# Transformer layer with gated FFNs, four-branch recurrent mixer and gated projection

A Trainium2 kernel in Tile, and a series of changes to it. Each change is traced through the code, then its result is given.

The kernel carries 256 tokens as two tiles of 128 rows through a gated FFN, a mixer with four branches, a second FFN and a gated projection, each followed by a residual add and a layer norm. Weight blocks are queued in `self.wq`; `pump` loads them by DMA and splits each into a high and a low float32r part, and `mm3` forms each product from three matmuls accumulated in a PSUM bank. Most large SBUF tiles share the tag "s" of pool `S` with `NSLOT` slots, PSUM tiles share eight banks in `P`, and small scratch lies in `W` and `C`. Generators advanced by `tick` interleave layer norms and branch work with the matmul stream. The semaphores between engines come from the tracked reads and writes of each tile, and a tile's slot is reused only after all its accessors are done.

## The inputs

The reference program's inputs, by name, type and shape:

~~~text
x: float32 [1, 256, 2048]
p: float32 [1, 1, 256, 256]
ln_g: float32 [1, 4, 2048]
ln_b: float32 [1, 4, 2048]
ffn_wi: float32 [1, 2, 2048, 11264]
ffn_wo: float32 [1, 2, 5632, 2048]
mix_w_in: float32 [1, 2048, 5640]
mix_w_out: float32 [1, 2048, 2048]
gdn_conv_w: float32 [1, 4, 1536]
gdn_A_log: float32 [1, 4]
gdn_dt_bias: float32 [1, 4]
gdn_norm_g: float32 [1, 128]
hgrn_lb_logits: float32 [1, 512]
hgrn_norm_g: float32 [1, 128]
s5_lam_re: float32 [1, 32, 64]
s5_lam_im: float32 [1, 32, 64]
s5_log_dt: float32 [1, 32]
s5_B_re: float32 [1, 32, 64, 16]
s5_B_im: float32 [1, 32, 64, 16]
s5_C_re: float32 [1, 32, 16, 64]
s5_C_im: float32 [1, 32, 16, 64]
s5_D: float32 [1, 512]
s5_glu_w: float32 [1, 512, 512]
s5_glu_b: float32 [1, 512]
lru_conv_w: float32 [1, 4, 512]
lru_conv_b: float32 [1, 512]
lru_wa: float32 [1, 8, 64, 64]
lru_ba: float32 [1, 512]
lru_wx: float32 [1, 8, 64, 64]
lru_bx: float32 [1, 512]
lru_param: float32 [1, 512]
branch_norm_g: float32 [1, 2, 512]
ple_w: float32 [1, 256, 2048]
ple_gate_w: float32 [1, 2048, 2048]
~~~

## The kernel

This version passes the check below. Parts that the changes do not touch are left out, as marked.

~~~python
import math
from contextlib import ExitStack
import concourse.bass as bass
import concourse.tile as tile
from concourse import mybir
from concourse._compat import with_exitstack
F32 = mybir.dt.float32
F32R = mybir.dt.float32r
AF = mybir.ActivationFunctionType
ALU = mybir.AluOpType
PSUM = bass.MemoryType.PSUM
D = 2048
KD = 16
DFF = 5632
NJ = 11
KF = 44
ALPHA = 2.0 ** 0.25
LN_EPS = 1e-5
RMS_EPS = 1e-6
NSLOT = 50
class Engine:
    def __init__(self, plan, name, eng):
        self.plan, self.name, self.eng = plan, name, eng
    def __getattr__(self, op):
        f = getattr(self.eng, op)
        if op == "dma_start":
            return f
        def call(*p, **kw):
            self.plan.note(self.name, op, kw.get("out", p[0] if p else None), kw)
            return f(*p, **kw)
        return call
class Plan:
    LAG = 200.0
    def __init__(self, nc):
        self.clk = {"PE": 0.0, "DVE": 0.0, "ACT": 0.0, "POOL": 0.0}
        self.chain = self.table = None
        self.tensor, self.vector = Engine(self, "PE", nc.tensor), Engine(self, "DVE", nc.vector)
        self.scalar, self.gpsimd = Engine(self, "ACT", nc.scalar), Engine(self, "POOL", nc.gpsimd)
        self.sync = nc.sync
    def cost(self, e, op, out, kw):
        n = 1
# ... lines 42 to 58 left out
    def note(self, e, op, out, kw):
        clk = self.clk
        c = self.cost(e, op, out, kw)
        if self.chain is None:
            clk[e] = clk[e] + c if e == "PE" else max(clk[e], clk["PE"] - 4000.0) + c
        else:
            clk[e] = max(clk[e], self.chain) + c
            self.chain = clk[e] + (0.0 if e == "PE" else self.LAG)
class Build:
    def __init__(self, ctx, tc, a, out):
        self.ctx, self.tc, self.nc, self.a, self.out = ctx, tc, Plan(tc.nc), a, out
        self.split_at = {}
        self.timed, self.ready, self.flag_at = [], {}, {}
        self.S = ctx.enter_context(tc.tile_pool(name="S", bufs=NSLOT))
        self.P = ctx.enter_context(tc.tile_pool(name="P", bufs=8, space=PSUM))
        self.C = ctx.enter_context(tc.tile_pool(name="C", bufs=1))
        self.W = ctx.enter_context(tc.tile_pool(name="W", bufs=2))
        self.uid = 0
        self.bg = []
        self.wq = []
        self.pd = self.ps = self.pg = 0
        self.cap = 1 << 30
        self.budget(3, 3)
        self.raw = {}
        self.hilo = {}
        self.flags = set()
        self.cnt = {}
        self.side = {}
        self.done = []
    def nm(self, s):
        self.uid += 1
        return f"{s}{self.uid}"
    def slot(self, shape, dt=F32, name="s"):
        n = 1
        for d in shape:
            n *= d
        t = self.S.tile([128, 1024], dt, tag="s", name=self.nm(name))
        v = t[:, :n]
        if len(shape) == 2:
            v = v.rearrange("p (a b) -> p a b", a=shape[0])
        elif len(shape) == 3:
            v = v.rearrange("p (a b c) -> p a b c", a=shape[0], b=shape[1])
        return v
    def bank(self, shape=(512,), name="ps"):
        t = self.P.tile([128, 512], F32, tag="p", name=self.nm(name))
        n = 1
        for d in shape:
            n *= d
        v = t[:, :n]
        if len(shape) == 2:
            v = v.rearrange("p (a b) -> p a b", a=shape[0])
        return v
    def work(self, n, tag, dt=F32, bufs=None):
        return self.W.tile([128, n], dt, tag=tag, name=self.nm(tag), bufs=bufs)
    def t2(self, a=0):
        t = self.slot((512,), F32, "t2")
        return t.rearrange("p (a b) -> p a b", a=a) if a else t
    def flag(self, key, after=None):
        p = self.nc
        self.flags.add(key)
        self.flag_at[key] = (max(p.clk.values()) if p.chain is None else p.chain) if after is None else p.clk["PE"] + after
    def wait(self, *keys):
        while not all(k in self.flags and self.flag_at[k] <= self.nc.clk["PE"] for k in keys):
            yield
    def spawn(self, g):
        self.timed.append(g)
        self.ready[id(g)] = self.nc.clk["PE"] if self.nc.chain is None else self.nc.chain
    def steps(self):
# ... lines 127 to 148 left out
    def y_done(self, key):
        self.cnt[key] = self.cnt.get(key, 0) + 1
    def tick(self, part=None):
        for g in list(self.bg):
            if part is not None and self.side.setdefault(id(g), len(self.side) % 2) != part:
                continue
            try:
                next(g)
            except StopIteration:
                self.bg.remove(g)
                self.done.append(g)
        return self.steps()
    def idle_tick(self):
        if not self.tick():
            self.nc.clk["PE"] += 100.0
    def drain(self):
        while self.bg or self.timed:
            self.idle_tick()
    def budget(self, split, raw):
        self.n_split, self.n_raw = split, raw
    def load_w(self, n):
        for _ in range(n):
            src = self.wq[self.pd]
            t = self.slot((1024,), F32, "wr")
            dst = t.rearrange("p (a b) -> p a b", a=2) if len(src.shape) == 3 else t
            self.nc.sync.dma_start(out=dst, in_=src)
            self.raw[self.pd] = t
            self.pd += 1
    def pump(self):
# ... lines 178 to 180 left out
        ed = min(max(self.pg + self.n_split, min(self.cap, n)) + self.n_raw, n) if self.cap < n else min(self.pg + self.n_split + self.n_raw, n)
        while self.pd < ed or self.ps < es:
            if self.pd < ed:
                self.load_w(1)
            if self.ps < min(es, self.pd):
                r = self.raw.pop(self.ps)
                hi = self.slot((1024,), F32R, "wh")
                lo = self.slot((1024,), F32R, "wl")
                nc.scalar.copy(out=hi, in_=r)
                nc.vector.tensor_tensor(out=lo, in0=r, in1=hi.bitcast(F32), op=ALU.subtract)
                self.hilo[self.ps] = (hi, lo)
                self.split_at[self.ps] = self.nc.clk["DVE"] + self.nc.LAG
                self.ps += 1
    def get(self):
        i = self.pg
        self.pg += 1
        self.pump()
        self.nc.clk["PE"] = max(self.nc.clk["PE"], self.split_at.pop(i, 0.0))
        return self.hilo.pop(i)
    def mm3(self, ps, xhi, xlo, whi, wlo, first, last):
        mm = self.nc.tensor.matmul
        mm(ps, lhsT=xhi, rhs=whi, start=first, stop=False)
        mm(ps, lhsT=xhi, rhs=wlo, start=False, stop=False)
        mm(ps, lhsT=xlo, rhs=whi, start=False, stop=last)
    def setup(self):
        nc, C = self.nc, self.C
        self.ident = C.tile([128, 128], F32, name="ident")
        self.nhalf = C.tile([128, 1], F32, name="nhalf")
        nc.vector.memset(self.nhalf, -0.5)
        warm = C.tile([128, 1], F32, name="warm")
        self.act(warm, self.nhalf, AF.Silu)
        z = self.slot((384,), F32, "z0")
        nc.vector.memset(z, 0.0)
        ps = self.bank((256,), "z")
        for i in range(4):
            nc.tensor.matmul(ps, lhsT=z[:, 0:128], rhs=z[:, 128:384], start=True, stop=True)
    def load_gb(self, i):
        g = [self.slot((1024,), F32, "g") for _ in range(2)]
        b = [self.slot((1024,), F32, "b") for _ in range(2)]
        for h in range(2):
            for t, s in ((g[h], self.a["ln_g"]), (b[h], self.a["ln_b"])):
                self.nc.scalar.dma_start(out=t, in_=s[0, i:i + 1, h * 1024:(h + 1) * 1024].partition_broadcast(128))
        return g, b
    def xpart(self, T, n):
        return self.x[T][n // 2][:, (n % 2) * 512:(n % 2) * 512 + 512]
    def evac(self, T, n, ps, st):
        nc = self.nc
        xs = self.xpart(T, n)
        nc.vector.scalar_tensor_tensor(out=xs, in0=xs, scalar=ALPHA, in1=ps, op0=ALU.mult, op1=ALU.add)
        nc.vector.bn_stats(out=st[:, n * 6:n * 6 + 6], in_=xs)
    def ln_gen(self, T, st, gb, last=False, late=False):
        nc = self.nc
        mv = self.work(2, "mv")
        nc.vector.bn_aggr(out=mv, in_=st)
        rs = self.work(2, "rs")
        nc.vector.tensor_scalar(out=rs[:, 0:1], in0=mv[:, 1:2], scalar1=LN_EPS, scalar2=None, op0=ALU.add)
        nc.gpsimd.tensor_tensor(out=rs[:, 1:2], in0=rs[:, 0:1], in1=self.nhalf, op=ALU.pow)
        if last and T == 0:
            ng = self.work(1, "ng")
            nc.vector.tensor_scalar(out=ng, in0=mv[:, 0:1], scalar1=-1.0, scalar2=None, op0=ALU.mult)
        g, b = gb
        def sl(t, n):
            return t[n // 2][:, (n % 2) * 512:(n % 2) * 512 + 512]
        def center(n):
            xs = self.xpart(T, n)
            nc.vector.scalar_tensor_tensor(out=xs, in0=xs, scalar=mv[:, 0:1], in1=sl(g, n), op0=ALU.subtract, op1=ALU.mult)
        def scale(n):
            xs = self.xpart(T, n)
            nc.vector.scalar_tensor_tensor(out=xs, in0=xs, scalar=rs[:, 1:2], in1=sl(b, n), op0=ALU.mult, op1=ALU.add)
        def store(n, eng):
            eng.dma_start(out=self.out[0, T * 128:(T + 1) * 128, n * 512:(n + 1) * 512], in_=self.xpart(T, n))
        if last and T == 0:
            nm = self.work(1, "nm")
            nc.gpsimd.tensor_tensor(out=nm, in0=ng, in1=rs[:, 1:2], op=ALU.mult)
            yield
            yield
            for n in range(4):
                xs = self.xpart(T, n)
                to = self.bank() if n == 1 else xs
                nc.scalar.activation(out=to, in_=xs, func=AF.Identity, scale=rs[:, 1:2], bias=nm)
                if n == 1:
                    yield
                    nc.vector.tensor_tensor(out=to, in0=to, in1=sl(g, n), op=ALU.mult)
                    nc.vector.tensor_tensor(out=xs, in0=to, in1=sl(b, n), op=ALU.add)
                else:
                    nc.gpsimd.tensor_tensor(out=xs, in0=xs, in1=sl(g, n), op=ALU.mult)
                    nc.gpsimd.tensor_tensor(out=xs, in0=xs, in1=sl(b, n), op=ALU.add)
                store(n, nc.sync)
                yield
            return
        if last:
            z = self.slot((384,), F32, "z0")
            nc.vector.memset(z, 0.0)
            ps = [self.bank() for _ in range(3)]
            for n in range(3):
                nc.tensor.matmul(ps[n], lhsT=self.ident, rhs=sl(b, n), start=True, stop=False)
            pz = self.bank((256,), "z")
            for i in range(6):
                nc.tensor.matmul(pz, lhsT=z[:, 0:128], rhs=z[:, 128:384], start=True, stop=True)
            center(0)
            dg = self.slot((128,), F32, "dg")
            self.ts(dg, self.ident, rs[:, 1:2], None, ALU.mult, ALU.bypass)
            for n in range(3):
                if n:
                    center(n)
                nc.tensor.matmul(ps[n], lhsT=dg, rhs=self.xpart(T, n), start=False, stop=True)
                nc.scalar.copy(out=self.xpart(T, n), in_=ps[n])
                store(n, nc.sync)
            center(3)
            scale(3)
            store(3, nc.scalar)
            return
        center(0)
        center(1)
        scale(0)
        scale(1)
        if T:
            for n in (2, 3):
                center(n)
                scale(n)
        for _ in range(3):
            yield
        for n in range(4):
            self.xt_piece(T, n)
            if T == 0 and n < 2:
                center(n + 2)
                scale(n + 2)
            for _ in range((2, 1)[T]):
                yield
        if T:
            self.lift()
    def lift(self, n=None):
        self.cap = self.cap + n if n else 1 << 30
        self.pump()
    def new_xt(self, pairs=False):
        self.pairs = pairs
        self.xh, self.xl, self.xp = [], [], []
    def more_xt(self):
        self.xh.append(self.slot((4, 256), F32R, "xh"))
        self.xl.append(self.slot((4, 256), F32R, "xl"))
    def xt_piece(self, T, n):
        nc = self.nc
        xs = self.xpart(T, n)
        ps = self.bank((4, 128), "xtp")
        for c in range(4):
            nc.tensor.transpose(ps[:, c], xs[:, c * 128:(c + 1) * 128], self.ident)
        if self.pairs:
            s = slice(T * 128, (T + 1) * 128)
# ... lines 329 to 334 left out
        if T == 0:
            self.more_xt()
        hi = self.xh[n][:, :, T * 128:(T + 1) * 128]
        nc.scalar.copy(out=hi, in_=ps)
        nc.vector.tensor_tensor(out=self.xl[n][:, :, T * 128:(T + 1) * 128], in0=ps, in1=hi.bitcast(F32), op=ALU.subtract)
    def xT(self, T, k):
        s = slice(T * 128, (T + 1) * 128)
        if self.pairs:
            t = self.xp[k // 2][:, k % 2]
            return t[:, 0, s], t[:, 1, s]
        return self.xh[k // 4][:, k % 4, s], self.xl[k // 4][:, k % 4, s]
    def hT(self, T, k):
        s = slice(T * 128, (T + 1) * 128)
        return self.hh[k // 4][:, k % 4, s], self.hl[k // 4][:, k % 4, s]
    def q_ffn(self, i):
        wi = self.a["ffn_wi"][0, i].rearrange("k (g f) -> k g f", g=2)
        for j in range(NJ):
            for k in range(KD):
                self.wq.append(wi[k * 128:(k + 1) * 128, :, j * 512:(j + 1) * 512])
        self.q_down(self.a["ffn_wo"][0, i], KF, 4)
    def q_down(self, w, K, last):
        order = [(k, h) for k in range(K - last) for h in range(2)] + [(k, h) for h in range(2) for k in range(K - last, K)]
        for k, h in order:
            self.wq.append(w[k * 128:(k + 1) * 128, h * 1024:(h + 1) * 1024])
    def groups(self, n, first, last=()):
        rest = n - sum(first) - sum(last)
        return list(first) + [1] * rest + list(last)
    def ffn(self, i, lead):
        nc = self.nc
        self.hh, self.hl = [], []
        def h_gen(j, T, pg, pu):
            sil = self.t2()
            nc.scalar.activation(out=sil, in_=pg, func=AF.Silu)
# ... lines 368 to 417 left out
        self.down(KF, self.hT, [2], [4], i * 2)
    def down(self, K, lhs, first, last, li, final=False, evac=None):
        gs = self.groups(K, first, last)
        ps = [None, None]
        st = [self.work(24, "st") for _ in range(2)]
        k0 = 0
        gb = None
        for gi, gn in enumerate(gs):
            end = k0 + gn == K
            if gi == max(len(gs) - 10, 0):
                gb = self.load_gb(li)
                self.budget(*((6, 2) if final else (7, 3)))
                if li == 0:
                    self.beta_dec()
            if gi == len(gs) - 6 and not final:
                self.budget(9, 2)
            if gi == len(gs) - 3 and not final:
                self.budget(14, 1)
            if end:
                self.drain()
                if not final:
                    self.cap = self.pg + 14
                    self.budget(6, 2)
                    self.new_xt(li == 0)
            wt = []
            for T in range(2):
                if k0 == 0:
                    if T:
                        self.drain() if K == KF else None
                    ps[T] = [self.bank() for _ in range(4)]
                if not end:
                    for kk in range(gn):
                        if T == 0:
                            wt += [self.get(), self.get()]
                        xhi, xlo = lhs(T, k0 + kk)
                        for n in range(4):
                            whi, wlo = wt[2 * kk + n // 2]
                            s = slice((n % 2) * 512, (n % 2) * 512 + 512)
                            self.mm3(ps[T][n], xhi, xlo, whi[:, s], wlo[:, s], k0 + kk == 0, False)
                        self.tick()
                else:
                    for n in range(4):
                        for kk in range(gn):
                            if T == 0 and n % 2 == 0:
                                wt.append(self.get())
                            xhi, xlo = lhs(T, k0 + kk)
                            whi, wlo = wt[kk + gn * (n // 2)]
                            s = slice((n % 2) * 512, (n % 2) * 512 + 512)
                            self.mm3(ps[T][n], xhi, xlo, whi[:, s], wlo[:, s], k0 + kk == 0, kk == gn - 1)
                            if kk == 1:
                                self.tick()
                        (evac or self.evac)(T, n, ps[T][n], st[T])
                        self.tick()
                    self.bg.append(self.ln_gen(T, st[T], gb, final, li == 2))
                    self.tick()
            k0 += gn
    def small(self, shape, name="m"):
        n = 1
        for d in shape:
            n *= d
        t = self.C.tile([128, n], F32, name=self.nm(name))
        if len(shape) == 2:
            t = t.rearrange("p (a b) -> p a b", a=shape[0])
        return t
    def tt(self, out, a, b, op, eng=None):
        (eng or self.nc.vector).tensor_tensor(out=out, in0=a, in1=b, op=op)
    def mul(self, out, a, b, eng=None):
        self.tt(out, a, b, ALU.mult, eng)
    def add(self, out, a, b, eng=None):
        self.tt(out, a, b, ALU.add, eng)
    def sub(self, out, a, b, eng=None):
        self.tt(out, a, b, ALU.subtract, eng)
    def ts(self, out, a, s1, s2, op0, op1):
        self.nc.vector.tensor_scalar(out=out, in0=a, scalar1=s1, scalar2=s2, op0=op0, op1=op1)
    def stt(self, out, a, s, b, op0, op1):
        self.nc.vector.scalar_tensor_tensor(out=out, in0=a, scalar=s, in1=b, op0=op0, op1=op1)
    def act(self, out, a, f, **kw):
        self.nc.scalar.activation(out=out, in_=a, func=f, **kw)
    def load_xt(self):
        nc = self.nc
        self.new_xt()
        for _ in range(4):
            self.more_xt()
        src = self.a["xT"].rearrange("(n c p) t -> p n c t", n=4, p=128)
        def ld(raw, n, c):
            nc.sync.dma_start(out=raw[:, c], in_=src[:, n, c])
        def split(raw, n, c):
            self.split_to(raw[:, c], self.xh[n][:, c], self.xl[n][:, c])
        raw = [self.slot((4, 256), F32, "xr") for _ in range(4)]
        ld(raw[0], 0, slice(0, 1))
        for k in range(1, KD + 1):
            if k > 3:
                self.load_w(1)
            else:
                t = self.slot((1024,), F32, "wr")
                for h in range(2):
                    nc.sync.dma_start(out=t[:, h * 512:h * 512 + 512], in_=self.wq[k - 1][:, h])
                self.raw[k - 1] = t
                self.pd = k
            if k < 4:
                ld(raw[0], 0, slice(k, k + 1))
            elif k % 2 == 0 and k < KD:
                ld(raw[k // 4], k // 4, slice(k % 4, k % 4 + 2))
            if k == 8:
                break
        self.xraw = (ld, split, raw)
        split(raw[0], 0, slice(0, 1))
        self.split_halves()
    def split_halves(self):
        nc = self.nc
        t = self.raw.pop(self.ps)
        hi, lo = self.slot((1024,), F32R, "wh"), self.slot((1024,), F32R, "wl")
        for h in range(2):
            c = slice(h * 512, h * 512 + 512)
            nc.scalar.copy(out=hi[:, c], in_=t[:, c])
            nc.vector.tensor_tensor(out=lo[:, c], in0=t[:, c], in1=hi[:, c].bitcast(F32), op=ALU.subtract)
        self.hilo[self.ps] = (hi, lo)
        self.ps += 1
    def first(self, k):
        ld, split, raw = self.xraw
        if 8 <= k + 10 < KD and k % 2 == 0:
            j = k + 10
            ld(raw[j // 4], j // 4, slice(j % 4, j % 4 + 2))
        k += 1
        if k < 4:
            split(raw[0], 0, slice(k, k + 1))
            if k < 3:
                self.split_halves()
        elif k < KD and k % 2 == 0:
            split(raw[k // 4], k // 4, slice(k % 4, k % 4 + 2))
    def load_x(self):
        self.x = [[self.slot((1024,), F32, "x") for _ in range(2)] for _ in range(2)]
        for T in range(2):
            for h in range(2):
                self.nc.gpsimd.dma_start(out=self.x[T][h], in_=self.a["x"][0, T * 128:(T + 1) * 128, h * 1024:(h + 1) * 1024])
    def load_params(self):
        nc, a = self.nc, self.a
        nc.sync.dma_start(out=self.ident, in_=a["cst"][:, 0:128])
        self.chp = self.small((96,), "chp")
        nc.sync.dma_start(out=self.chp, in_=a["chp"])
        self.row = self.small((264,), "row")
        nc.sync.dma_start(out=self.row, in_=a["row"].partition_broadcast(128))
        self.sI = self.C.tile([16, 8], F32, name="sI")
        nc.sync.dma_start(out=self.sI, in_=a["cst"][0:16, 2240:2248])
        self.ones = self.small((128,), "ones")
        nc.vector.memset(self.ones, 1.0)
        self.eps_rms = self.small((1,), "epsr")
        nc.vector.memset(self.eps_rms, RMS_EPS)
    def ch(self, i):
        return self.chp[:, i:i + 4]
    def softplus(self, x, n):
        W = lambda: self.small((n,), "sp")
        e, s, s2, q, mx = W(), W(), W(), W(), W()
        self.act(e, x, AF.Abs)
        yield
        self.act(e, e, AF.Exp, scale=-1.0)
        yield
        self.ts(s, e, 2.0, None, ALU.add, ALU.bypass)
# ... lines 576 to 585 left out
        for d in (15, 13, 11, 9, 7, 5, 3):
            self.stt(q, q, 1.0 / d, s2, ALU.add, ALU.mult)
            yield
        self.stt(q, q, 1.0, s, ALU.add, ALU.mult)
        yield
        self.stt(q, q, 2.0, mx, ALU.mult, ALU.add)
        return q
    def prep_small(self):
# ... lines 594 to 621 left out
    def s5_prep(self):
        nc, a = self.nc, self.a
        S = lambda *sh: self.small(sh, "s5")
# ... lines 625 to 634 left out
        MAGIC = 12582912.0
# ... lines 636 to 642 left out
        def rnd(n, v):
            self.ts(n, v, I2PI, MAGIC, ALU.mult, ALU.add)
            yield
            self.ts(n, n, MAGIC, None, ALU.subtract, ALU.bypass)
            yield
# ... lines 648 to 734 left out
        BC = self.slot((1024,), F32, "bc")
# ... lines 736 to 760 left out
        def table():
            t = self.slot((8, 128), F32, "s5T")
            nc.gpsimd.memset(t, 0.0)
            return t.rearrange("p g (j h d) -> p g j h d", j=4, h=2)
        def store(tab, j):
            def go(f):
                for h in range(2):
                    s = slice(64 * h, 64 * h + 64)
                    f(tab[s, :, j, h, :], s)
            return go
        flat = lambda t: t.rearrange("p g j h d -> p (g j h d)")
        mat = lambda t: t.rearrange("p g j h d -> p g (j h d)")
        for hf in range(2):
            q = slice(8 * hf, 8 * hf + 8)
            M = [table(), table()]
# ... lines 776 to 790 left out
            L = [table(), table()]
            Z = [table(), table()]
# ... lines 793 to 827 left out
    def s5_load(self, idx):
        t = [self.slot((1024,), F32, "s5l") for _ in idx]
        for v, i in zip(t, idx):
            self.nc.gpsimd.dma_start(out=v, in_=self.s5tab[i])
        return t
    def split_to(self, src, hi, lo):
        self.nc.scalar.copy(out=hi, in_=src)
        self.sub(lo, src, hi.bitcast(F32))
# ... lines 836 to 859 left out
    def s5_pre(self):
        self.s5t = self.s5_load([0, 1, 2, 3, 10, 11, 12])
    def s5(self, ps):
# ... lines 863 to 865 left out
        U = self.slot((16, 64), F32, "U")
# ... lines 867 to 970 left out
    def new_y(self, key):
        self.y[key] = (self.slot((4, 256), F32R, "yh"), self.slot((4, 256), F32R, "yl"))
    def gate_in(self, T, ps, gz, norm):
        z = gz[:, T].rearrange("p (a b) -> p a b", a=4)
        self.act(z, ps, AF.Silu)
        self.mul(z, z, norm[:, None, :].to_broadcast([128, 4, 128]))
    def hgrn_f(self, ps):
        F, K = self.slot((4, 256), F32, "F"), self.slot((4, 256), F32, "K")
# ... lines 979 to 988 left out
    def hgrn_q(self, ps):
        nc = self.nc
        F, K = self.hF, self.hK
# ... lines 992 to 1006 left out
        Q = self.slot((4, 256), F32, "Q")
# ... lines 1008 to 1013 left out
        for lv in range(7):
# ... lines 1015 to 1030 left out
            if lv < 6:
                Fn = self.t2()[:, :8 * np_].rearrange("p (a b) -> p a b", a=8)
                self.mul(Fn, fl[:, :, :, 0], fl[:, :, :, 1])
                Fc = Fn
# ... lines 1035 to 1037 left out
    def hgrn_o(self):
        nc = self.nc
        yield from self.wait("bq")
        at, Q, K, v = self.hat, self.hQ, self.hK, self.hv
        kT = self.t2(4)
        ps = self.bank((4, 128), "kT")
        for h in range(4):
            nc.tensor.transpose(ps[:, h], K[:, h, 0:128], self.ident)
        nc.scalar.copy(out=kT, in_=ps)
        yield
        S = self.t2(4)
        ps = self.bank((4, 128), "S")
        for h in range(4):
            nc.tensor.matmul(ps[:, h], lhsT=kT[:, h], rhs=v[:, 0, h * 128:(h + 1) * 128], start=True, stop=True)
        nc.scalar.copy(out=S, in_=ps)
        yield
        self.new_y("b")
        for n in range(2):
            po = self.bank((4, 128), "po")
            for h in range(4):
                nc.tensor.matmul(po[:, h], lhsT=at[:, 2 * h + n], rhs=v[:, n, h * 128:(h + 1) * 128], start=True, stop=n == 0)
                if n:
                    nc.tensor.matmul(po[:, h], lhsT=Q[:, h, 128:256], rhs=S[:, h], start=False, stop=True)
            self.spawn(self.tail(po, n, "b"))
            yield
            yield
    def conv(self, ps, acc, w, bias=None):
        nc = self.nc
        for c in range(4):
            kw = {} if bias is None else {"bias": bias[:, c:c + 1]}
            self.act(acc[:, c], ps[c // 2][:, c % 2], AF.Identity, scale=w[:, c * 4 + 3:c * 4 + 4], **kw)
        yield
        for c in range(4):
            for i in range(3):
                d = 3 - i
                self.stt(acc[:, c, d:], ps[c // 2][:, c % 2, :256 - d], w[:, c * 4 + i:c * 4 + i + 1], acc[:, c, d:], ALU.mult, ALU.add)
            if c % 2:
                yield
    def gdn_bd(self, ps):
        nc = self.nc
        bd = self.slot((256,), F32, "bd")[0:16]
        nc.scalar.copy(out=bd, in_=ps)
        yield
        pt = self.bank((2, 8), "bdt")
        for T in range(2):
            nc.tensor.matmul(pt[:, T], lhsT=bd[:, T * 128:(T + 1) * 128], rhs=self.sI, start=True, stop=True)
        S = lambda *sh: self.small(sh, "gd")
        be, x, g = S(2, 4), S(8), S(8)
        self.act(be, pt[:, :, 0:4], AF.Sigmoid)
        bdt = self.row[:, 4:8][:, None, :].to_broadcast([128, 2, 4])
        self.add(x.rearrange("p (a b) -> p a b", a=2), pt[:, :, 4:8], bdt)
        yield
        sp = yield from self.softplus(x, 8)
        eA = self.eA[:, None, :].to_broadcast([128, 2, 4])
        self.stt(g.rearrange("p (a b) -> p a b", a=2), sp.rearrange("p (a b) -> p a b", a=2), -1.0, eA, ALU.mult, ALU.mult)
        yield
        G, Gl, eG, ek, bg = S(8), S(8), S(8), S(8), S(8)
        pg = self.bank((2, 8), "pG")
        nc.tensor.matmul(pg[:, 0], lhsT=self.triU, rhs=g, start=True, stop=True)
        nc.tensor.matmul(pg[:, 1], lhsT=self.ones, rhs=g, start=True, stop=True)
        nc.vector.tensor_copy(out=G, in_=pg[:, 0])
        nc.vector.tensor_copy(out=Gl, in_=pg[:, 1])
        self.act(eG, G, AF.Exp)
        self.sub(ek, Gl, G)
        self.act(ek, ek, AF.Exp)
        self.mul(bg, be.rearrange("p a b -> p (a b)"), eG)
        self.be, self.eG, self.ek, self.bgk = be, eG, ek, bg
        self.flag("bd")
        yield
        self.DTi, self.DTs = self.slot((2, 4, 128), F32, "DTi"), self.slot((2, 4, 128), F32, "DTs")
        for n in range(2):
            pb = self.bank((4, 128), "Gbc")
            for h in range(4):
                i = n * 4 + h
                nc.tensor.matmul(pb[:, h], lhsT=g[:, i:i + 1].to_broadcast([128, 128]), rhs=self.triU, start=True, stop=True)
            d, ds = self.DTi[:, n], self.DTs[:, n]
            for h in range(4):
                i = n * 4 + h
                self.ts(d[:, h], pb[:, h], G[:, i:i + 1], 0.0, ALU.subtract, ALU.min)
            yield
            self.act(d, d, AF.Exp)
            self.mul(ds, d, self.strU[:, None, :].to_broadcast([128, 4, 128]))
            self.mul(d, d, self.triU[:, None, :].to_broadcast([128, 4, 128]))
            yield
        self.flag("D")
    def tok(self, src, n):
        ps = self.bank((4, 128), "tok")
        for h in range(4):
            self.nc.tensor.transpose(ps[:, h], src[:, h, n * 128:(n + 1) * 128], self.ident)
        return ps
    def l2(self, ps, scale):
        nc = self.nc
        sq = self.t2(4)
        ss = self.work(4, "ss", bufs=4)
        self.act(sq, ps, AF.Square)
# ... lines 1133 to 1139 left out
    def tr_to(self, src, dst, neg=False):
        ps = self.bank((4, 128), "trt")
        for h in range(4):
            self.nc.tensor.transpose(ps[:, h], src[:, h], self.ident)
        self.nc.scalar.copy(out=dst, in_=ps)
    def col(self, v, n):
        return v[:, n * 4:n * 4 + 4][:, :, None].to_broadcast([128, 4, 128])
    def gdn_k(self, ps):
# ... lines 1148 to 1152 left out
        H = lambda nm: self.slot((2, 4, 128), F32, nm)
# ... lines 1154 to 1205 left out
    def gdn_inv(self, n):
        nc = self.nc
        AT = self.AT[:, n]
        TQ = self.slot((2, 4, 128), F32, "TQ")
        T, Q = TQ[:, 0], TQ[:, 1]
# ... lines 1211 to 1259 left out
    def gdn_o(self):
# ... lines 1261 to 1264 left out
        SW = self.slot((2, 4, 128), F32, "SW")
# ... lines 1266 to 1295 left out
    def lru_x(self, ps):
# ... lines 1297 to 1303 left out
        for w, dst, bcol in ((0, r, 68), (1, gi, 72)):
            for b in range(2):
# ... lines 1306 to 1309 left out
                for i in range(2):
                    c = 2 * b + i
                    self.act(dst[:, c], pg[:, i], AF.Sigmoid, bias=self.ch(bcol)[:, c:c + 1])
            yield
        self.mul(xc, gi, xc)
        yield
        a, m = self.slot((4, 256), F32, "la"), gi
        for c in range(4):
            self.act(a[:, c], r[:, c], AF.Exp, scale=self.la8[:, c:c + 1])
        for c in range(4):
            self.act(r[:, c], r[:, c], AF.Tanh, scale=self.p8[:, c:c + 1])
        self.mul(m, a, a)
        yield
        self.stt(m, m, 1.0, r, ALU.add, ALU.mult)
        self.act(m, m, AF.Sqrt)
        yield
# ... lines 1326 to 1339 left out
    CHUNKS = (("t", 3080, "bi"), ("c", 4104, "cu"), ("c", 512, "ak"), ("c", 0, "aq"), ("c", 2568, "bf"), ("c", 1024, "av"),
              ("c", 2056, "bq"), ("c", 4616, "dx"), ("c", 5128, "dg"), ("t", 3592, "bg"), ("t", 1536, "az"))
    ORDER = (("c", 1024), ("d", 1536), ("b", 512), ("a", 0))
    def q_mix(self):
        wi = self.a["mix_w_in"][0]
        for _, c0, _ in self.CHUNKS:
            for k in range(8):
                self.wq.append(wi[k * 256:(k + 1) * 256, c0:c0 + 512].rearrange("(a p) n -> p a n", p=128))
        wo = self.a["mix_w_out"][0]
        for half in range(2):
            for _, r0 in self.ORDER[:3]:
                for c in range(4):
                    self.wq.append(wo[r0 + c * 128:r0 + c * 128 + 128, half * 1024:(half + 1) * 1024])
        r0 = self.ORDER[3][1]
        self.q_down(wo[r0:r0 + 512], 4, 4)
    def beta_dec(self):
        nc = self.nc
        w = self.slot((16, 8), F32, "wbd")
        nc.gpsimd.dma_start(out=w, in_=self.a["mix_w_in"][0, :, 2048:2056].rearrange("(k p) n -> p k n", p=128))
        whl = self.slot((16, 16), F32R, "wbh")
        hi, lo = whl[:, :, 0:8], whl[:, :, 8:16]
        nc.scalar.copy(out=hi, in_=w)
        self.sub(lo, w, hi.bitcast(F32))
        self.wbd = whl
    def mix(self, lead):
        nc = self.nc
        mm = nc.tensor.matmul
        self.y, self.gz = {}, {}
        for ci, (kind, c0, key) in enumerate(self.CHUNKS):
            gs = self.groups(8, lead if ci == 0 else (2,), (2,) if kind == "c" else ())
            t0 = 0
            ps = None
            for gn in gs:
                wt = []
                if kind == "c":
                    wt = [[w.rearrange("p (a n) -> p a n", a=2) for w in self.get()] for _ in range(gn)]
                    ps = ps or []
                    for cp in range(2):
                        for kk in range(gn):
                            whi, wlo = wt[kk]
                            for a in range(2):
                                k = (t0 + kk) * 2 + a
# ... lines 1382 to 1393 left out
                        if t0 + gn == 8:
                            if cp == 0:
                                m = self.slot((4, 256), F32, "in")
                            for c in (2 * cp, 2 * cp + 1):
                                nc.scalar.copy(out=m[:, c], in_=ps[c][:, 1])
                                self.add(m[:, c], m[:, c], ps[c][:, 0])
                else:
                    if ps is None:
                        ps = [self.bank(), self.bank()]
                    for T in range(2):
                        for kk in range(gn):
# ... lines 1405 to 1407 left out
                            for s in range(2):
                                k = (t0 + kk) * 2 + s
                                xhi, xlo = self.xT(T, k)
                                self.mm3(ps[T], xhi, xlo, whi[:, s], wlo[:, s], k == 0, k == 15)
                            if gn > 1:
# ... lines 1413 to 1415 left out
                t0 += gn
            if ci == 0:
                mk = [self.slot((8, 128), F32, "msk") for _ in range(2)]
                for i in range(2):
                    nc.gpsimd.dma_start(out=mk[i], in_=self.a["cst"][:, 128 + i * 1024:128 + (i + 1) * 1024].rearrange("p (a b) -> p a b", a=8))
                m = lambda i: mk[i // 8][:, i % 8]
                self.triU, self.strU = m(0), m(1)
# ... lines 1423 to 1431 left out
                self.spawn(self.gdn_bd(pb[0:16]))
            self.chunk_done(key, [m[:, 0:2], m[:, 2:4]] if kind == "c" else ps)
        self.out_proj()
    def chunk_done(self, key, ps):
# ... lines 1436 to 1443 left out
        elif key == "bi":
            self.hv = self.slot((2, 512), F32, "hv")
            for T in range(2):
                nc.scalar.copy(out=self.hv[:, T], in_=ps[T])
        else:
            f = {"cu": self.s5, "ak": self.gdn_k, "aq": self.gdn_q, "av": self.gdn_v, "bf": self.hgrn_f, "bq": self.hgrn_q,
# ... lines 1450 to 1455 left out
    def y_lhs(self, key):
        return lambda T, c: tuple(t[:, c, T * 128:(T + 1) * 128] for t in self.y[key])
    def out_proj(self):
        ps = [[None] * 4 for _ in range(2)]
        st = [self.work(24, "st") for _ in range(2)]
        for half in range(2):
            for oi, (key, _) in enumerate(self.ORDER[:3]):
# ... lines 1463 to 1470 left out
                    whi, wlo = self.get()
                    for T in range(2):
                        if oi == 0 and c == 0:
                            for q in range(2):
                                ps[T][2 * half + q] = self.bank()
                        xhi, xlo = self.y_lhs(key)(T, c)
                        for q in range(2):
                            s = slice(q * 512, q * 512 + 512)
                            self.mm3(ps[T][2 * half + q], xhi, xlo, whi[:, s], wlo[:, s], oi == 0 and c == 0, False)
                    self.tick()
        gb = self.load_gb(1)
        self.drain()
        self.cap = self.pg + 14
        self.budget(6, 2)
        self.new_xt()
        wt = []
        for T in range(2):
            for n in range(4):
                for c in range(4):
                    if T == 0 and n % 2 == 0:
                        wt.append(self.get())
                    xhi, xlo = self.y_lhs(self.ORDER[3][0])(T, c)
                    whi, wlo = wt[c + 4 * (n // 2)]
                    s = slice((n % 2) * 512, (n % 2) * 512 + 512)
                    self.mm3(ps[T][n], xhi, xlo, whi[:, s], wlo[:, s], False, c == 3)
                    if c == 1:
                        self.tick()
                self.evac(T, n, ps[T][n], st[T])
                self.tick()
            self.bg.append(self.ln_gen(T, st[T], gb))
            self.tick()
    def busy(self, key):
        return self.cnt.get(key, 0) < {"a": 2, "b": 2, "c": 1, "d": 1}[key]
    def q_ple(self):
        w, g = self.a["ple_w"][0], self.a["ple_gate_w"][0]
        for half in range(2):
            for k in range(2):
                self.wq.append(w[k * 128:(k + 1) * 128, half * 1024:(half + 1) * 1024])
        self.q_down(g, KD, 6)
    def ple_load(self):
        nc = self.nc
        pt = self.slot((2, 256), F32, "pt")
        nc.gpsimd.dma_start(out=pt, in_=self.a["pT"].rearrange("(k p) t -> p k t", p=128))
        for _ in range(8):
            yield
        pT = self.slot((4, 256), F32R, "pT")
        self.pT = (pT[:, 0:2], pT[:, 2:4])
        self.split_to(pt, *self.pT)
    def ple(self):
        nc = self.nc
        self.act(self.work(1, "warm"), self.nhalf, AF.Sigmoid)
        pw = [[self.slot((1024,), F32, "pw") for _ in range(2)] for _ in range(2)]
        for half in range(2):
            wt = [self.get() for _ in range(2)]
            for q in range(2):
                n = 2 * half + q
                s = slice(q * 512, q * 512 + 512)
                for T in range(2):
                    ps = self.bank()
                    for k in range(2):
                        xhi, xlo = (t[:, k, T * 128:(T + 1) * 128] for t in self.pT)
                        self.mm3(ps, xhi, xlo, wt[k][0][:, s], wt[k][1][:, s], k == 0, k == 1)
                    nc.scalar.copy(out=pw[T][half][:, s], in_=ps)
                    self.tick()
        def evac(T, n, ps, st):
            self.act(ps, ps, AF.Sigmoid)
            self.mul(ps, ps, pw[T][n // 2][:, (n % 2) * 512:(n % 2) * 512 + 512])
            self.evac(T, n, ps, st)
        self.down(KD, self.xT, [4], [6], 3, True, evac)
    def run(self):
        self.setup()
        self.q_ffn(0)
        self.q_mix()
        self.q_ffn(1)
        self.q_ple()
        self.load_xt()
        self.ffn(0, [])
        self.mix([6])
        self.ffn(1, [6])
        self.ple()
        self.drain()
@with_exitstack
def kernel_body(ctx: ExitStack, tc: tile.TileContext, a, out):
    b = Build(ctx, tc, a, out)
    with tc.manual_schedule():
        b.run()
def _pack(inputs):
# ... lines 1558 to 1560 left out
    arr = {k: np.ascontiguousarray(g[k]) for k in ("x", "ln_g", "ln_b", "ffn_wi", "ffn_wo", "mix_w_in", "mix_w_out",
                                                    "s5_glu_w", "ple_w", "ple_gate_w")}
    arr["xT"] = np.ascontiguousarray(g["x"][0].T)
    arr["pT"] = np.ascontiguousarray(g["p"][0, 0].T)
    def chan(v):
        v = v.reshape(-1, 128)
        return v.T
    def taps(w):
        return w.T.reshape(-1, 128, 4).transpose(1, 0, 2).reshape(128, -1)
# ... lines 1570 to 1574 left out
    def st(v):
        return v.reshape(16, 2, 64).transpose(1, 2, 0).reshape(128, 16)
    def stp(v):
        return v.reshape(16, 2, 64, 16).transpose(1, 2, 0, 3).reshape(128, 256)
# ... lines 1579 to 1601 left out
    cst[0:16, 2240:2248] = np.tile(np.eye(8), (2, 1))
    arr["cst"] = cst
    return arr
def kernel(**inputs):
# ... lines 1606 to 1609 left out
    a = {k: nc.dram_tensor("in_" + k, v.shape, mybir.dt.from_np(v.dtype), kind="ExternalInput").ap() for k, v in arr.items()}
    out = nc.dram_tensor("out", (1, 256, D), F32, kind="ExternalOutput").ap()
# ... lines 1612 to 1616 left out
~~~

## The check

Each version is built for the chip and then run in the instruction-level simulator with its race detector on. The run must end, and the outputs must be finite and agree with the reference within bounds. A version can fail by a data race (a PSUM bank conflict among them), a semaphore race, a deadlock, NaN or inf, wrong values, a read of memory that it has not written, or a refusal by the build. The simulator fills memory that was never written with NaN and refuses most reads of bytes that still belong to an earlier tile. Tile gives a tile its slot at its first write; tiles of one tag take their slots in the order in which the code first writes them, while other ready work may be reordered; a deadlock over slots is found when the kernel is built.

## Change 1, to the kernel above

~~~diff
--- before.py
+++ after.py
@@ -511,9 +511,9 @@
             else:
                 t = self.slot((1024,), F32, "wr")
                 for h in range(2):
-                    nc.sync.dma_start(out=t[:, h * 512:h * 512 + 512], in_=self.wq[k - 1][:, h])
-                self.raw[k - 1] = t
-                self.pd = k
+                    nc.sync.dma_start(out=t[:, h * 512:h * 512 + 512], in_=self.wq[0][:, h])
+                self.raw[0] = t
+                self.pd = 1
             if k < 4:
                 ld(raw[0], 0, slice(k, k + 1))
             elif k % 2 == 0 and k < KD:
~~~

For each of the first three `k` values, the `else` branch in `load_xt` now loads `self.wq[0]` and sets `self.raw[0]` and `self.pd = 1`, where it used index `k - 1` and `self.pd = k`. Two things are to be checked: whether each `self.raw` entry that `split_halves` or `pump` pops holds the `self.wq` block of its index, and whether every "wr" tile written there gives its slot in `S` back.

For `k` = 1, 2 and 3 the branch fills a fresh tile `t` from `self.wq[0]` with two half-width DMAs, and `self.raw[0]` ends up naming the third one with `self.pd` at 1. For `k` = 4 to 8, `load_w(1)` runs five times. It reads `self.wq[self.pd]` and sets `self.raw[self.pd] = t` before `self.pd += 1`, so keys 1 to 5 hold blocks 1 to 5. `split_halves` and `pump` both pop key `self.ps` and file the result under `self.hilo[self.ps]`, and `pump` fetches later blocks through the same `load_w`. Key and block agree for every entry; blocks 1 and 2 are only fetched on later trips.

The first two "wr" tiles have their two DMA writes as sole accessors. A slot is released after a tile's accessors, so theirs return once those DMAs land, with no reader needed. The third is read by the copies and subtractions of `split_halves` and is released after them. The loop writes 3 + 5 = 8 "wr" tiles and three "xr" tiles against `NSLOT = 50`, so none waits on a slot that cannot return.

Verdict: it passes the check.

Result: the version passed the check.

## Change 2, on top of change 1

~~~diff
--- before.py
+++ after.py
@@ -269,26 +269,22 @@
                 yield
             return
         if last:
-            z = self.slot((384,), F32, "z0")
-            nc.vector.memset(z, 0.0)
-            ps = [self.bank() for _ in range(3)]
-            for n in range(3):
+            ps = [self.bank() for _ in range(2)]
+            for n in range(2):
                 nc.tensor.matmul(ps[n], lhsT=self.ident, rhs=sl(b, n), start=True, stop=False)
-            pz = self.bank((256,), "z")
-            for i in range(6):
-                nc.tensor.matmul(pz, lhsT=z[:, 0:128], rhs=z[:, 128:384], start=True, stop=True)
             center(0)
             dg = self.slot((128,), F32, "dg")
             self.ts(dg, self.ident, rs[:, 1:2], None, ALU.mult, ALU.bypass)
-            for n in range(3):
+            for n in range(2):
                 if n:
                     center(n)
                 nc.tensor.matmul(ps[n], lhsT=dg, rhs=self.xpart(T, n), start=False, stop=True)
                 nc.scalar.copy(out=self.xpart(T, n), in_=ps[n])
                 store(n, nc.sync)
-            center(3)
-            scale(3)
-            store(3, nc.scalar)
+            for n in range(2, 4):
+                center(n)
+                scale(n)
+                store(n, nc.scalar)
             return
         center(0)
         center(1)
@@ -506,7 +502,7 @@
         raw = [self.slot((4, 256), F32, "xr") for _ in range(4)]
         ld(raw[0], 0, slice(0, 1))
         for k in range(1, KD + 1):
-            if k > 3:
+            if k > 1:
                 self.load_w(1)
             else:
                 t = self.slot((1024,), F32, "wr")
@@ -522,17 +518,14 @@
                 break
         self.xraw = (ld, split, raw)
         split(raw[0], 0, slice(0, 1))
-        self.split_halves()
-    def split_halves(self):
-        nc = self.nc
-        t = self.raw.pop(self.ps)
+        t = self.raw.pop(0)
         hi, lo = self.slot((1024,), F32R, "wh"), self.slot((1024,), F32R, "wl")
         for h in range(2):
             c = slice(h * 512, h * 512 + 512)
             nc.scalar.copy(out=hi[:, c], in_=t[:, c])
             nc.vector.tensor_tensor(out=lo[:, c], in0=t[:, c], in1=hi[:, c].bitcast(F32), op=ALU.subtract)
-        self.hilo[self.ps] = (hi, lo)
-        self.ps += 1
+        self.hilo[0] = (hi, lo)
+        self.ps = 1
     def first(self, k):
         ld, split, raw = self.xraw
         if 8 <= k + 10 < KD and k % 2 == 0:
@@ -541,8 +534,6 @@
         k += 1
         if k < 4:
             split(raw[0], 0, slice(k, k + 1))
-            if k < 3:
-                self.split_halves()
         elif k < KD and k % 2 == 0:
             split(raw[k // 4], k // 4, slice(k % 4, k % 4 + 2))
     def load_x(self):
~~~

The last layer norm's second token tile sends two column parts through the PE and two through the vector engine, without the zero matmuls, and only the first weight block is loaded and split by halves. Two things are to be checked: whether all four parts are scaled, shifted and stored after their final write, and whether `pump` fills `self.hilo` in `self.wq` order starting from `self.ps = 1`.

For the second token tile, `ps` holds two banks, each opened by `self.ident` times `sl(b, n)` with `start=True`. Each `bank()` is 512 fp32 wide, and the Trainium skill's page "PSUM — Partial Sum Buffer" limits what an opening matmul clears to its own bank, so the two groups stay apart. `center(0)` and `center(1)` leave (x − mean)·g, the `dg` matmul adds that times `rs[:, 1:2]`, and `nc.scalar.copy` writes it back before `store(n, nc.sync)`. Parts 2 and 3 each run `center(n)`, `scale(n)`, `store(n, nc.scalar)`, where the store reads what `scale(n)` wrote. That makes four stores for four parts. `pz` had no reader, so no term goes with it.

In `load_xt`, `k` = 1 sets `self.raw[0]`, and seven `load_w(1)` calls set keys 1 to 7, leaving `self.pd` at 8. The inline split pops key 0, files `self.hilo[0]` and sets `self.ps = 1`. `pump` then pops `self.raw[self.ps]`, files `self.hilo[self.ps]` and adds one, and `get` calls it before popping index `i`. The indices run 1, 2, 3 onward without a gap, in queue order.

Verdict: it passes the check.

Result: the version passed the check.

## Change 3, to the kernel above

~~~diff
--- before.py
+++ after.py
@@ -251,7 +251,7 @@
             eng.dma_start(out=self.out[0, T * 128:(T + 1) * 128, n * 512:(n + 1) * 512], in_=self.xpart(T, n))
         if last and T == 0:
             nm = self.work(1, "nm")
-            nc.gpsimd.tensor_tensor(out=nm, in0=ng, in1=rs[:, 1:2], op=ALU.mult)
+            nc.gpsimd.tensor_tensor(out=nm, in0=rs[:, 0:1], in1=rs[:, 1:2], op=ALU.mult)
             yield
             yield
             for n in range(4):
@@ -269,18 +269,13 @@
                 yield
             return
         if last:
-            z = self.slot((384,), F32, "z0")
-            nc.vector.memset(z, 0.0)
-            ps = [self.bank() for _ in range(3)]
-            for n in range(3):
+            ps = [self.bank() for _ in range(2)]
+            for n in range(2):
                 nc.tensor.matmul(ps[n], lhsT=self.ident, rhs=sl(b, n), start=True, stop=False)
-            pz = self.bank((256,), "z")
-            for i in range(6):
-                nc.tensor.matmul(pz, lhsT=z[:, 0:128], rhs=z[:, 128:384], start=True, stop=True)
             center(0)
             dg = self.slot((128,), F32, "dg")
             self.ts(dg, self.ident, rs[:, 1:2], None, ALU.mult, ALU.bypass)
-            for n in range(3):
+            for n in range(2):
                 if n:
                     center(n)
                 nc.tensor.matmul(ps[n], lhsT=dg, rhs=self.xpart(T, n), start=False, stop=True)
~~~

In the last layer norm, `nm` is now formed from `rs[:, 0:1]` instead of `ng`, and the second token tile's PE path covers two column parts, without the zero matmuls. Two things are to be checked: whether `rs[:, 0:1]` holds the negated mean when `nm` is computed, and whether each of the four parts of `self.xpart(T, n)` is normalised and stored.

`rs[:, 0:1]` is written once, by the `tensor_scalar` that adds `LN_EPS` to `mv[:, 1:2]`, so it holds variance plus epsilon. `rs[:, 1:2]` is that value to the power −0.5. The negated mean sits in `ng`, which nothing reads now. `nm` therefore becomes the standard deviation, and the `AF.Identity` activation for the first token tile adds it as a bias in place of −mean·rstd. This is a fault, but its results are finite numbers.

For the second token tile both loops over `ps` now run `n` = 0 and 1, and the dropped zero matmuls had no reader. The unchanged tail calls `center(3)`, `scale(3)` and `store(3, nc.scalar)`, then returns. No call carries `n` = 2: that part is neither centred nor scaled, and no `store` sends it out.

With `T` = 1 and `n` = 2, `store` would have covered rows 128 to 255 and columns 1024 to 1535 of `self.out`. That rectangle is never written and keeps the simulator's NaN fill. The output is therefore not finite, which fails before the closeness of the first tile's wrong values can matter.

Verdict: it produces NaN or inf.

Result: the version produced NaN or inf.

~~~text
output 0 (1, 256, 2048): relative error nan (under 2e-2 is asked for); farthest at (0, 128, 1024): nan for 0.5328512191772461; 65536 of 524288 elements are not finite
~~~

## Change 4, on top of change 2

~~~diff
--- before.py
+++ after.py
@@ -236,8 +236,7 @@
         nc.vector.tensor_scalar(out=rs[:, 0:1], in0=mv[:, 1:2], scalar1=LN_EPS, scalar2=None, op0=ALU.add)
         nc.gpsimd.tensor_tensor(out=rs[:, 1:2], in0=rs[:, 0:1], in1=self.nhalf, op=ALU.pow)
         if last and T == 0:
-            ng = self.work(1, "ng")
-            nc.vector.tensor_scalar(out=ng, in0=mv[:, 0:1], scalar1=-1.0, scalar2=None, op0=ALU.mult)
+            nc.vector.tensor_scalar(out=rs[:, 0:1], in0=mv[:, 0:1], scalar1=-1.0, scalar2=None, op0=ALU.mult)
         g, b = gb
         def sl(t, n):
             return t[n // 2][:, (n % 2) * 512:(n % 2) * 512 + 512]
@@ -251,7 +250,7 @@
             eng.dma_start(out=self.out[0, T * 128:(T + 1) * 128, n * 512:(n + 1) * 512], in_=self.xpart(T, n))
         if last and T == 0:
             nm = self.work(1, "nm")
-            nc.gpsimd.tensor_tensor(out=nm, in0=ng, in1=rs[:, 1:2], op=ALU.mult)
+            nc.gpsimd.tensor_tensor(out=nm, in0=rs[:, 0:1], in1=rs[:, 1:2], op=ALU.mult)
             yield
             yield
             for n in range(4):
@@ -284,7 +283,7 @@
             for n in range(2, 4):
                 center(n)
                 scale(n)
-                store(n, nc.scalar)
+                store(n, nc.sync)
             return
         center(0)
         center(1)
~~~

The negated mean for the last layer norm's first token tile is written into `rs[:, 0:1]` in place of `ng`, and the second token tile's last two stores move to `nc.sync`. Two things are to be checked: whether the write of `rs[:, 0:1]` is ordered after the `pow` on `nc.gpsimd` has read it, and whether those stores wait for `scale(n)` to finish.

`pow` on `nc.gpsimd` reads `rs[:, 0:1]` and writes `rs[:, 1:2]`. The new `tensor_scalar` on the vector engine follows it in the code and writes the same column of the same tile. Tracked accesses include a write after a read, so the vector instruction waits for the `pow` to complete. The product for `nm` then reads `rs[:, 0:1]` after that vector write and `rs[:, 1:2]` after the `pow`, which gives −mean times rstd. With `scale=rs[:, 1:2]` and `bias=nm` the activation forms (x − mean)·rstd. No other line reads `rs[:, 0:1]`, and the second token tile keeps its own `rs`.

`store(n, nc.sync)` reads `self.xpart(T, n)`, which `scale(n)` wrote on the vector engine, so the DMA depends on that write whichever queue issues it. The Trainium skill's page "DMA: Bandwidth & Descriptors" places such a wait on the issuing sequencer, ahead of the transfer. `center(n)` and `scale(n)` touch columns that no earlier store reads, and nothing rewrites the parts afterwards, so waiting in turn on the sync queue closes no circle. Parts 2 and 3 leave with their final values.

Verdict: it passes the check.

Result: the version passed the check.
